# A change to a kernel

A Trainium2 kernel in Tile. Each change is traced through the code before it is run; then its result is given, and at the end why.

## The inputs

From the reference program:

~~~python
D_MODEL = 1024
BATCH = 1
SEQ = 2048
DEPTH = 1
GRID_W = 64
CTX_LEN = 256
EPS = 1e-6
MLA_HEADS = 4
MLA_Q_LORA = 256
MLA_KV_LORA = 128
MLA_NOPE = 128
MLA_ROPE = 64
MLA_V = 128
MLA_WIDTH = MLA_HEADS * MLA_V
ROPE_BASE = 10000.0
ATTN_BLOCK = 128
HG_HEADS = 4
HG_K = 128
HG_V = 64
HG_WIDTH = HG_HEADS * HG_V
HG_CHUNK = 64
FN_GROUPS = 4
FN_GROUP_DIM = 64
FN_WIDTH = FN_GROUPS * FN_GROUP_DIM
MIX_WIDTH = MLA_WIDTH + HG_WIDTH + FN_WIDTH
FFN_HIDDEN = -(-8 * D_MODEL // (3 * 256)) * 256
O_CQ = 0
O_CKV = O_CQ + MLA_Q_LORA
O_KR = O_CKV + MLA_KV_LORA
O_HQ = O_KR + MLA_ROPE
O_HFF = O_HQ + HG_HEADS * HG_K
O_HFB = O_HFF + HG_HEADS * HG_K
O_HI = O_HFB + HG_HEADS * HG_K
O_HG = O_HI + HG_WIDTH
O_FN = O_HG + HG_WIDTH
IN_WIDTH = O_FN + FN_WIDTH
kernel_name = 'hybrid_mla_hgrn2_fnet_dit'
_drawn_inputs = setup_inputs
def setup_inputs(seed: int = 0) -> dict:
    key = jax.random.key(seed)
    ks = jax.random.split(key, 20)
    f32 = jnp.float32
    def nrm(k, shape, scale):
        return jax.random.normal(k, shape, f32) * scale
    def gain(k, shape):
        return 1.0 + 0.02 * jax.random.normal(k, shape, f32)
    return {
        'x': nrm(ks[0], (BATCH, SEQ, D_MODEL), 1.0),
        'c': nrm(ks[1], (BATCH, D_MODEL), 1.0),
        'ctx': nrm(ks[2], (BATCH, CTX_LEN, D_MODEL), 1.0),
        'c_ctx': nrm(ks[3], (D_MODEL,), 1.0),
        'w_mod': nrm(ks[4], (DEPTH, D_MODEL, 6 * D_MODEL), D_MODEL ** -0.5),
        'b_mod': nrm(ks[5], (DEPTH, 6 * D_MODEL), 0.02),
        'norm1_g': gain(ks[6], (DEPTH, D_MODEL)),
        'norm2_g': gain(ks[7], (DEPTH, D_MODEL)),
        'w_in': nrm(ks[8], (DEPTH, D_MODEL, IN_WIDTH), D_MODEL ** -0.5),
        'q_norm_g': gain(ks[9], (DEPTH, MLA_Q_LORA)),
        'w_uq': nrm(ks[10], (DEPTH, MLA_Q_LORA, MLA_HEADS * (MLA_NOPE + MLA_ROPE)), MLA_Q_LORA ** -0.5),
        'kv_norm_g': gain(ks[11], (DEPTH, MLA_KV_LORA)),
        'w_ukv': nrm(ks[12], (DEPTH, MLA_KV_LORA, MLA_HEADS * (MLA_NOPE + MLA_V)), MLA_KV_LORA ** -0.5),
        'lb_param': nrm(ks[13], (DEPTH, 2, HG_HEADS * HG_K), 1.0),
        'hg_norm_g': gain(ks[14], (DEPTH, HG_WIDTH)),
        'w_fourier': nrm(ks[15], (DEPTH, FN_WIDTH, FN_WIDTH), FN_WIDTH ** -0.5),
        'w_out': nrm(ks[16], (DEPTH, MIX_WIDTH, D_MODEL), MIX_WIDTH ** -0.5),
        'w_gate_up': nrm(ks[17], (DEPTH, D_MODEL, 2 * FFN_HIDDEN), D_MODEL ** -0.5),
        'w_down': nrm(ks[18], (DEPTH, FFN_HIDDEN, D_MODEL), FFN_HIDDEN ** -0.5),
        'final_norm_g': gain(ks[19], (D_MODEL,)),
    }
def setup_inputs(seed=0):
    import zlib
    import numpy as np
    out = dict(_drawn_inputs(seed))
    spreads = {}
    factors = {'ctx': 8.0,
     'norm1_g': 7.032,
     'norm2_g': 13.646,
     'q_norm_g': 24.172,
     'kv_norm_g': 27.106,
     'hg_norm_g': 21.642,
     'final_norm_g': 22.835}
    for name, (base, spread) in spreads.items():
        noise = np.random.default_rng([zlib.crc32(name.encode()), seed]).standard_normal(out[name].shape)
        drawn = base * np.exp(spread * noise) if base else spread * noise
        out[name] = __import__('jax').numpy.asarray(drawn.astype(out[name].dtype))
    for name, factor in factors.items():
        out[name] = (out[name] * factor).astype(out[name].dtype)
    return out
~~~

## The kernel

This version passes the check below. Parts that the changes do not touch are left out, as marked.

~~~python
import math
from contextlib import ExitStack
import numpy as np
import concourse.bass as bass
import concourse.tile as tile
from concourse import mybir
from concourse._compat import with_exitstack
F32 = mybir.dt.float32
F32R = mybir.dt.float32r
U8 = mybir.dt.uint8
AF = mybir.ActivationFunctionType
ALU = mybir.AluOpType
AX = mybir.AxisListType
PSUM = bass.MemoryType.PSUM
DRAM = bass.MemoryType.DRAM
P = 128
D = 1024
KT = D // P
SEQ = 2048
CTX = 256
NTOK = SEQ + CTX
TB = 512
NB = SEQ // TB
# ... lines 24 to 27 left out
C_CKV, C_KR, C_HQ, C_HFF, C_HFB, C_HI, C_HG, C_FN = 256, 384, 448, 960, 1472, 1984, 2240, 2496
V_C, V_CC, V_N1, V_N2, V_BM, V_LB, V_QG, V_ROWS = 0, 8, 16, 24, 32, 80, 88, 90
def strided(t, offset, dims):
    a = t[:]
    return bass.AP(tensor=a.tensor, offset=a.offset + offset, ap=[list(a.ap[0])] + [list(d) for d in dims])
@with_exitstack
def tile_backbone(
    ctx: ExitStack, tc: tile.TileContext,
    x, c, ctx_in, c_ctx, w_mod, b_mod, norm1_g, norm2_g, w_in, q_norm_g, w_uq, kv_norm_g, w_ukv,
    lb_param, hg_norm_g, w_fourier, w_out, w_gate_up, w_down, final_norm_g,
    k_ident, k_masks, k_rope, k_dft64, k_dft, out, debug=None, stop=99,
):
    nc = tc.nc
    pe, act, dve, pool, sp = nc.tensor, nc.scalar, nc.vector, nc.gpsimd, nc.sync
    dram = ctx.enter_context(tc.tile_pool(name="dram", bufs=1, space=DRAM))
    const = ctx.enter_context(tc.tile_pool(name="const", bufs=1))
    mlap = [dram.tile([CTX if b == NB else TB, 512], F32, name=f"mlap{b}") for b in range(NB + 1)]
# ... lines 45 to 52 left out
    def hi(eng, dst, src):
        if eng is pool:
            pool.tensor_scalar(dst, src, 1.0, 0.0, ALU.mult, ALU.add)
        elif eng is act:
            act.copy(dst, src)
        else:
            dve.tensor_copy(dst, src)
    def lo(dst, src, h, eng=None):
        (eng or dve).tensor_tensor(dst, src, h, ALU.subtract)
# ... lines 62 to 78 left out
    ones = const.tile([P, P], F32, name="ones")
    dve.memset(ones, 1.0)
    def rstd(rp, ssq, n, scale, name):
        m = rp.tile([P, 16], F32, tag="rs_m", name=name + "m")
        r = rp.tile([P, 16], F32, tag="rs_r", name=name + "r")
        pool.tensor_scalar(m[:, :n], ssq, scale, EPS, ALU.mult, ALU.add)
# ... lines 85 to 87 left out
    b4 = p1.enter_context(tc.tile_pool(name="p1b4", bufs=4, reuse_waits="tile"))
    def load_x(blk):
        src, w, t0, T, bi = blk
        xs = []
        for t in range(T // P):
            xt = b4.tile([P, D], F32, tag="xt", name="xt")
            sp.dma_start(xt, src[t0 + t * P:t0 + (t + 1) * P, :])
            xs.append(xt)
        return xs
    blocks = [(ctx_in[0], 1, 0, CTX, NB)] + [(x[0], 0, b * TB, TB, b) for b in range(NB)]
    with ExitStack() as ph:
# ... lines 99 to 102 left out
        pl = ph.enter_context(tc.tile_pool(name="p0", bufs=1, reuse_waits="tile"))
        wpl = ph.enter_context(tc.tile_pool(name="p0w", bufs=4, reuse_waits="tile"))
        ps0 = ph.enter_context(tc.tile_pool(name="p0ps", bufs=1, reuse_waits="tile", space=PSUM))
        first = pl.tile([V_N1, P], F32, name="first")
        rest = pl.tile([V_ROWS - V_N1, P], F32, name="rest")
# ... lines 108 to 110 left out
        wts0 = []
        def mod_rows(kt):
            wt = wpl.tile([P, 2048], F32, name="wt")
            sp.dma_start(wt, w_mod[0, kt * P:(kt + 1) * P, 0:2048])
            wts0.append(wt)
        mod_rows(0)
        for r0, n, src in (
            (V_N1, 8, norm1_g.rearrange("o (k p) -> (o k) p", p=P)),
            (V_N2, 8, norm2_g.rearrange("o (k p) -> (o k) p", p=P)),
            (V_BM, 48, b_mod.rearrange("o (k p) -> (o k) p", p=P)),
            (V_LB, 8, lb_param.rearrange("o d (k p) -> (o d k) p", p=P)),
            (V_QG, 2, q_norm_g.rearrange("o (k p) -> (o k) p", p=P)),
        ):
            sp.dma_start(rest[r0 - V_N1:r0 - V_N1 + n, :], src)
        pst = ps0.tile([P, V_ROWS], F32, name="pst")
        pe.transpose(pst[:, 0:V_N1], first, ident[:V_N1, :V_N1])
        dve.tensor_copy(vecs[:, 0:V_N1], pst[:, 0:V_N1])
        act.activation(csil, vecs[:, V_C:V_C + 16], AF.Silu)
        pe.transpose(pst[:, V_N1:V_ROWS], rest, ident[:V_ROWS - V_N1, :V_ROWS - V_N1])
        dve.tensor_copy(vecs[:, V_N1:V_ROWS], pst[:, V_N1:V_ROWS])
        lbv = vecs[:, V_LB:V_LB + 8]
        le = pl.tile([P, 8], F32, name="le")
        ls = pl.tile([P, 8], F32, name="ls")
        dve.tensor_sub(le, lbv, lbv)
        act.activation(le, le, AF.Exp)
        dve.reciprocal(ls, le)
# ... lines 137 to 168 stand in the diff
    with p1 as ph:
        e2 = ph.enter_context(tc.tile_pool(name="p1e2", bufs=2, reuse_waits="tile"))
        ea = ph.enter_context(tc.tile_pool(name="p1ea", bufs=1, reuse_waits="tile"))
        wp = ph.enter_context(tc.tile_pool(name="p1w", bufs=2, reuse_waits="tile"))
        xmp = ph.enter_context(tc.tile_pool(name="p1xm", bufs=9, reuse_waits="tile"))
        odd = ph.enter_context(tc.tile_pool(name="p1odd", bufs=1, reuse_waits="tile"))
        cp = ph.enter_context(tc.tile_pool(name="p1c", bufs=1, reuse_waits="tile"))
        b1 = ph.enter_context(tc.tile_pool(name="p1b1", bufs=1, reuse_waits="tile"))
        b2 = ph.enter_context(tc.tile_pool(name="p1b2", bufs=2, reuse_waits="tile"))
        e1 = ph.enter_context(tc.tile_pool(name="p1e1", bufs=1, reuse_waits="tile"))
        eb = ph.enter_context(tc.tile_pool(name="p1eb", bufs=1, reuse_waits="tile"))
        hp = [ph.enter_context(tc.tile_pool(name="p1even", bufs=1, reuse_waits="tile")), odd]
        pss = ph.enter_context(tc.tile_pool(name="p1pss", bufs=2, reuse_waits="tile", space=PSUM))
        psm = ph.enter_context(tc.tile_pool(name="p1psm", bufs=4, reuse_waits="tile", space=PSUM))
        ps1 = ph.enter_context(tc.tile_pool(name="p1ps1", bufs=1, reuse_waits="tile", space=PSUM))
        early = {}
        def load_raw(cols, n, k0, nk):
            raw = wp.tile([P, 1536], F32, tag="wraw", bufs=3, name="wraw")
            rv = raw[:, :nk * n].rearrange("p (k n) -> p k n", k=nk)
            o = 0
            for s, wd in cols:
                sp.dma_start(rv[:, :, o:o + wd],
                             w_in[0, k0 * P:(k0 + nk) * P, s:s + wd].rearrange("(k p) n -> p k n", p=P))
                o += wd
            return raw
        def pieces(n):
            step = min(4, 1536 // n)
            return [(k0, min(step, KT - k0)) for k0 in range(0, KT, step)]
# ... lines 197 to 221 stand in the diff
            dve.memset(state[h], 0.0)
        def load_w(cols, n, k0, nk, eng):
            raw = early.pop((cols[0], k0), None)
            if raw is None:
                raw = load_raw(cols, n, k0, nk)
            wh = wp.tile([P, 1536], F32R, tag="wh", name="wh")
            wl = wp.tile([P, 1536], F32R, tag="wl", name="wl")
            hi(eng, wh[:, :nk * n], raw[:, :nk * n])
            lo(wl[:, :nk * n], raw[:, :nk * n], wh[:, :nk * n])
            return (wh[:, :nk * n].rearrange("p (k n) -> p k n", k=nk),
                    wl[:, :nk * n].rearrange("p (k n) -> p k n", k=nk))
        def prep(blk, xs):
            src, w, t0, T, bi = blk
            nt = T // P
            ssq = e2.tile([P, 4], F32, tag="ssq", name="ssq")
            for t in range(nt):
                junk = ea.tile([P, D], mybir.dt.bfloat16, tag="junk", name="junk")
                act.activation(junk, xs[t], AF.Square, accum_out=ssq[:, t:t + 1])
            r = rstd(e2, ssq[:, :nt], nt, 1.0 / D, "rx")
            for t in range(nt):
# ... lines 242 to 251 stand in the diff
                xm = e2.tile([P, TB], F32, tag="xmt", name="xmt")
                act.activation(xm[:, :T], pt[:, po:po + T], AF.Identity, bias=modt[:, w, k:k + 1], scale=gain1[:, w, k:k + 1])
                if w == 0:
                    h = xmp.tile([P, TB], F32R, tag="xh", name="xh")
# ... lines 256 to 282 stand in the diff
            return acc
        def feature_major(xm, blk, cols):
            T = blk[3]
            n = sum(wd for _, wd in cols)
# ... lines 287 to 295 stand in the diff
            return acc
        def hgrn(blk, h, acc, vt):
            lat = blk[1] == 0
            T = blk[3]
            nch = T // P
            bi = blk[4]
            ch0 = 4 * bi
            hs = slice(h * 64, (h + 1) * 64)
            if lat:
                pq, pff, pfb = acc
            else:
                pff, pfb = acc
            if lat:
                f3 = hp[h % 2].tile([P, 3, T], F32, tag="f3", name="f3")
                k2 = hp[h % 2].tile([P, 2, T], F32, tag="k2", name="k2")
            else:
                f3 = ea.tile([P, 2, T], F32, tag="rope", name="f3c")
                k2 = ea.tile([P, 2, T], F32, tag="junk", name="k2c")
            act.activation(f3[:, 0, :], pff[:, :T], AF.Sigmoid)
            act.activation(f3[:, 1, :], pfb[:, :T], AF.Sigmoid)
            for d in range(2):
                i = d * 4 + h
                pool.tensor_scalar(f3[:, d, :], f3[:, d, :], omlb[:, i:i + 1], lbt[:, i:i + 1], ALU.mult, ALU.add)
            pool.tensor_scalar(k2, f3[:, 0:2, :], -1.0, 1.0, ALU.mult, ALU.add)
            if lat:
                pool.tensor_scalar(f3[:, 2, :], f3[:, 0, :], 1.0, 0.0, ALU.mult, ALU.add)
                q = hp[h % 2].tile([P, T], F32, tag="q", name="q")
                act.activation(q, pq[:, :T], AF.Sigmoid)
                dve.tensor_tensor(q, pq[:, :T], q, ALU.mult)
                q2 = hp[h % 2].tile([P, 2, T], F32, tag="q2", name="q2")
                dve.tensor_tensor(q2, f3[:, 1:3, :], strided(q, 0, [[0, 2], [1, T]]), ALU.mult)
                kd = b1.tile([P, T], F32, tag="kd", name="kd")
                dve.tensor_tensor(kd, k2[:, 0, :], k2[:, 1, :], ALU.add)
                pr = b1.tile([P, TB], F32, tag="pr", name="pr")
            tt = f3
            ns = 3 if lat else 2
            m = 1
            while m < P:
                npair = T // (2 * m)
                nb = T // m
                if lat and m <= 16:
                    ku = b2.tile([P, T], F32, tag="ku", name="ku")
                    act.copy(strided(ku, 0, [[2 * m, npair], [m, 2], [1, m]]),
                             strided(k2, 0, [[2 * m, npair], [T + m, 2], [1, m]]))
                    psl = pss.tile([P, TB], F32, tag="hs", name="psl")
                    for cc in range(nch):
                        cs = slice(cc * P, (cc + 1) * P)
                        pe.matmul(psl[:, cs], ku[:, cs],
                                  strided(q2, cc * P, [[2 * m, 64 // m], [T + m, 2], [1, m]]), start=True, stop=True)
                    if m == 1:
                        act.copy(pr, psl)
                    else:
                        dve.copy_predicated(pr, masks[:, {2: 0, 4: 1, 8: 2, 16: 3}[m], :], psl)
                elif lat:
                    if m == 32:
                        pf = pss.tile([P, TB], F32, tag="hs", name="pfin")
# ... lines 352 to 354 left out
                    for cc in range(nch):
                        for pp in range(64 // m):
                            a = pp * 2 * m
                            g = cc * P + a
                            pe.matmul(pf[a:a + m, g + m:g + 2 * m], k2[:, 0, g:g + m], q2[:, 1, g + m:g + 2 * m],
                                      start=True, stop=True, tile_position=(0, a))
                            pe.matmul(pf[a + m:a + 2 * m, g:g + m], k2[:, 1, g + m:g + 2 * m], q2[:, 0, g:g + m],
                                      start=True, stop=True, tile_position=(0, a + m))
                kv = strided(k2, 0, [[2 * m, npair], [T + m, 2], [1, m]])
                dve.tensor_tensor(kv, kv, strided(tt, 1, [[2, npair], [nb - 1, 2], [0, m]]), ALU.mult)
                if lat:
                    qv = strided(q2, 0, [[2 * m, npair], [T + m, 2], [1, m]])
                    dve.tensor_tensor(qv, qv, strided(tt, nb + 1, [[2, npair], [nb - 1, 2], [0, m]]), ALU.mult)
                nt_ = b1.tile([P, 3, npair], F32, tag=f"tt{m}", name=f"tt{m}")
# ... lines 369 to 373 left out
            kt = b1.tile([P, 2, 4, P], F32, tag="kt", name="kt")
            for d in range(2):
                pk = ps1.tile([P, TB], F32, tag="tp", name="pk")
                for cc in range(nch):
                    pe.transpose(pk[:, cc * P:(cc + 1) * P], k2[:, d, cc * P:(cc + 1) * P], ident)
                (act.copy if d else dve.tensor_copy)(kt[:, d, :nch, :], pk[:, :T].rearrange("p (c k) -> p c k", k=P))
            pd = ps1.tile([P, 2, 4, 64], F32, tag="ho", name="pd")
            for d in range(2):
                for cc in range(nch):
                    pe.matmul(pd[:, d, cc, :], kt[:, d, cc, :], vt[:, cc, hs], start=True, stop=True)
# ... lines 384 to 387 left out
            for cc in range(nch):
                sts.append(state[h])
                sn = b2.tile([P, 64], F32, tag=f"S{h}", bufs=6, name=f"S{h}")
                dve.scalar_tensor_tensor(sn, state[h], tt[:, 0, cc:cc + 1], pd[:, 0, cc, :], ALU.mult, ALU.add)
                state[h] = sn
            if lat:
                dve.copy_predicated(pr, masks[:, 4, :], pf)
                act.dma_start(qbs[bi][h], q2[:, 0, :])
                po = ps1.tile([P, 2, 4, 64], F32, tag="ho", name="po")
                for cc in range(nch):
                    cs = slice(cc * P, (cc + 1) * P)
                    pe.matmul(po[:, 0, cc, :], pr[:, cs], vt[:, cc, hs], start=True, stop=False)
                    pe.matmul(po[:, 0, cc, :], q2[:, 1, cs], sts[cc], start=False, stop=True)
                ot = b2.tile([P, 4, 64], F32, tag="ot", name="ot")
                act.copy(ot, po[:, 0, :, :])
                act.dma_start(os_[bi][:, hs].rearrange("(c p) n -> p c n", p=P), ot)
        def fourier_in(xm, blk):
            acc = feature_major(xm, blk, [(C_FN, 256)])
            zh = e1.tile([P, 2, TB], F32R, tag="zh", name="zh")
            zl = e1.tile([P, 2, TB], F32R, tag="zl", name="zl")
            for f in range(2):
                hi(act, zh[:, f, :], acc[f])
                lo(zl[:, f, :], acc[f], zh[:, f, :])
            for t in range(4):
                ts = slice(t * P, (t + 1) * P)
                pu = psm.tile([P, 512], F32, tag="mm", name="pu")
                for f in range(2):
                    mm3(pu, zh[:, f, ts], zl[:, f, ts], cwh[:, f, :], cwl[:, f, :], f == 0, f == 1)
                uv = e1.tile([P, 512], F32, tag="uv", bufs=2, name="uv")
                act.copy(uv, pu)
                sp.dma_start((uva[blk[4]] if blk[4] < NB - 1 else uvz)[t * P:(t + 1) * P, :], uv)
        def attention_in(xm, blk):
            _, w, t0, T, bi = blk
            lat = w == 0
            nt = T // P
            c0 = 0 if lat else C_CKV
            acc = token_major(xm, blk, [(c0, 448 - c0)])
            pt = ea.tile([P, 4, 448], F32, tag="pt", name="pt")
            sq = e2.tile([P, 2, 4], F32, tag="sq", name="sq")
            for t in range(nt):
                act.copy(pt[:, t, c0:448], acc[t][:, :448 - c0])
                junk = ea.tile([P, D], mybir.dt.bfloat16, tag="junk", name="junk2")
                if lat:
                    act.activation(junk[:, :256], pt[:, t, 0:256], AF.Square, accum_out=sq[:, 0, t:t + 1])
                act.activation(junk[:, 256:384], pt[:, t, 256:384], AF.Square, accum_out=sq[:, 1, t:t + 1])
            rq = rstd(e2, sq[:, 0, :], 4, 1.0 / 256, "rq") if lat else None
            rk = rstd(e2, sq[:, 1, :nt], nt, 1.0 / 128, "rk")
            for t in range(nt):
                if lat:
                    dve.tensor_scalar(pt[:, t, 0:256], pt[:, t, 0:256], rq[:, t:t + 1], None, ALU.mult)
                dve.scalar_tensor_tensor(pt[:, t, 256:384], pt[:, t, 256:384], rk[:, t:t + 1], kvg, ALU.mult, ALU.mult)
            if lat:
                rope = ea.tile([P, 2, 4, 64], F32, tag="rope", name="rope")
                for s in range(2):
                    sp.dma_start(rope[:, s], k_rope[s, t0:t0 + TB, :].rearrange("(c p) n -> p c n", p=P))
                ra = eb.tile([P, 4, 64], F32, tag="ra", name="ra")
                rb = eb.tile([P, 4, 64], F32, tag="rb", name="rb")
                kr = pt[:, :, 384:448]
                dve.tensor_tensor(ra, kr, rope[:, 0], ALU.mult)
                krv = kr.rearrange("p c (a s n) -> p c a s n", a=2, s=2)
                rbv = rb.rearrange("p c (a s n) -> p c a s n", a=2, s=2)
                snv = rope[:, 1].rearrange("p c (a s n) -> p c a s n", a=2, s=2)
                for s in range(2):
                    dve.tensor_tensor(rbv[:, :, :, s, :], krv[:, :, :, 1 - s, :], snv[:, :, :, s, :], ALU.mult)
                dve.tensor_tensor(kr, ra, rb, ALU.add)
            sp.dma_start(mlap[bi][:, c0:448].rearrange("(c p) n -> p c n", p=P), pt[:, :nt, c0:448])
            sp.dma_start(mlap[bi][:, 448:512].rearrange("(c p) n -> p c n", p=P), pt[:, :nt, 384:448])
        def attention_weights():
            dve.tensor_scalar(qg, vecs[:, V_QG:V_QG + 2], 1.0 / math.sqrt(192.0), None, ALU.mult)
            uq = ea.tile([P, 2, 4, 192], F32, tag="pt", name="uq")
            sp.dma_start(uq, w_uq[0].rearrange("(k p) (h n) -> p k h n", p=P, h=4))
            ukv = e1.tile([P, 4, 2, P], F32, tag="zh", name="ukv")
            sp.dma_start(ukv, w_ukv[0].rearrange("p (h s n) -> p h s n", h=4, s=2))
            def parts(src, shape, o):
                h = e1.tile([P, 512], F32R, tag="uv", bufs=2, name="wph")
                hv = h.rearrange("p (a h n) -> p a h n", a=shape[0], h=shape[1])
                hi(act, hv, src)
                sp.dma_start(wts[:, o:o + 512], h.bitcast(F32))
                l = e1.tile([P, 512], F32R, tag="uv", bufs=2, name="wpl")
                lv = l.rearrange("p (a h n) -> p a h n", a=shape[0], h=shape[1])
                for a in range(shape[0]):
                    lo(lv[:, a], src[:, a], hv[:, a])
                sp.dma_start(wts[:, o + 512:o + 1024], l.bitcast(F32))
            parts(uq[:, :, :, 128:192], (2, 4), 2048)
            parts(strided(ukv, P, [[0, 1], [2 * P, 4], [1, P]]), (1, 4), 3072)
            wabv = wts[:].rearrange("p (x n) -> p x n", n=P)
            for h in range(4):
                pt = pss.tile([P, 512], F32, tag="hs", name="ptw")
                pe.transpose(pt[:, 0:P], ukv[:, h, 0, :], ident)
                for k in range(2):
                    pe.transpose(pt[:, P * (k + 1):P * (k + 2)], uq[:, k, h, 0:128], ident)
                wt = ea.tile([P, 3, P], F32, tag="rope", name="wtt")
                dve.tensor_copy(wt, pt[:, 0:384].rearrange("p (a b) -> p a b", a=3))
                pw = pss.tile([P, 512], F32, tag="hs", name="ptw2")
                for k in range(2):
                    pe.matmul(pw[:, k * P:(k + 1) * P], wt[:, k + 1, :], wt[:, 0, :], start=True, stop=True)
                pwv = pw[:, 0:256].rearrange("p (k n) -> p k n", k=2)
                wh = eb.tile([P, 2, P], F32R, tag="ra", name="wah")
                wl = eb.tile([P, 2, P], F32R, tag="rb", name="wal")
                hi(act, wh, pwv)
                lo(wl, pwv, wh)
                for k in range(2):
                    sp.dma_start(wabv[:, k * 4 + h, :], wh[:, k, :].bitcast(F32))
                    sp.dma_start(wabv[:, 8 + k * 4 + h, :], wl[:, k, :].bitcast(F32))
        def values_in(xm, blk, vp):
            _, w, t0, T, bi = blk
            nt = T // P
            acc = token_major(xm, blk, [(C_HI, 512 if w == 0 else 256)])
            vt = vp.tile([P, 4, 256], F32, tag="vt", name="vt")
            for t in range(nt):
                dve.tensor_copy(vt[:, t, :], acc[t][:, 0:256])
                if w == 0:
                    gt = hp[0].tile([P, 256], F32, tag="gt", bufs=2, name="gt")
                    act.activation(gt, acc[t][:, 256:512], AF.Sigmoid)
# ... lines 502 to 524 stand in the diff
            for h in range(4):
# ... lines 526 to 533 stand in the diff
            if not end:
                xm = nxm
    gpool = ctx.enter_context(tc.tile_pool(name="gpool", bufs=1, side="right", reuse_waits="tile"))
    g1b = gpool.tile([P, D], F32, name="g1b")
    g2b = gpool.tile([P, D], F32, name="g2b")
    tail = ctx.enter_context(ExitStack())
    tailps = ctx.enter_context(ExitStack())
    with ExitStack() as ph:
        vp = tail.enter_context(tc.tile_pool(name="p3v", bufs=1, side="right", reuse_waits="tile"))
        qp1 = ph.enter_context(tc.tile_pool(name="p3q1", bufs=1, reuse_waits="tile"))
        qp2 = ph.enter_context(tc.tile_pool(name="p3q2", bufs=2, reuse_waits="tile"))
        cp = ph.enter_context(tc.tile_pool(name="p3c", bufs=1, reuse_waits="tile"))
        psp = tailps.enter_context(tc.tile_pool(name="p3psp", bufs=2, reuse_waits="tile", space=PSUM))
        pso = tailps.enter_context(tc.tile_pool(name="p3pso", bufs=1, reuse_waits="tile", space=PSUM))
        wvh = vp.tile([P, 4, P], F32R, name="wvh")
        wvl = vp.tile([P, 4, P], F32R, name="wvl")
        ckh = vp.tile([P, NKEY, P], F32R, name="ckh")
        ckl = vp.tile([P, NKEY, P], F32R, name="ckl")
        wpeh = cp.tile([P, 2, 256], F32R, name="wpeh")
        wpel = cp.tile([P, 2, 256], F32R, name="wpel")
        wabh = cp.tile([P, 2, 4, P], F32R, name="wabh")
        wabl = cp.tile([P, 2, 4, P], F32R, name="wabl")
        kth = cp.tile([P, NTOK], F32R, name="kth")
        ktl = cp.tile([P, NTOK], F32R, name="ktl")
        kp = cp.tile([P, NTOK], F32R, name="kp")
        def keys(g):
            kv = qp2.tile([P, 2, 256], F32, tag=f"q{g // 2 % 4}", name="kv")
            sp.dma_start(kv, mlap[g // 4][(g % 4) * P:(g % 4 + 2) * P, 256:512].rearrange("(c p) n -> p c n", p=P))
            hi(act, ckh[:, g:g + 2, :], kv[:, :, 0:128])
            lo(ckl[:, g:g + 2, :], kv[:, :, 0:128], ckh[:, g:g + 2, :], pool)
            pt = ps1.tile([P, 512], F32, tag=f"p{'ab'[g // 2 % 2]}{g // 4 % 2}", name="ptk")
# ... lines 565 to 568 left out
            hi(act, kth[:, gs], pt[:, 0:256])
            lo(ktl[:, gs], pt[:, 0:256], kth[:, gs])
            hi(act, kp[:, gs], pt[:, 256:512])
            lo(kp[64:P, gs], pt[64:P, 256:512], kp[64:P, gs])
        def queries(b):
# ... lines 574 to 577 left out
            rope = qp1.tile([P, 2, 4, 64], F32, tag="rope", name="rope3")
            for s in range(2):
                sp.dma_start(rope[:, s], k_rope[s, t0:t0 + TB, :].rearrange("(c p) n -> p c n", p=P))
            ch = qp1.tile([P, 2, TB], F32R, tag="ch", name="ch")
            cl = qp1.tile([P, 2, TB], F32R, tag="cl", name="cl")
            heads = [None] * 4
            def normed(k):
                pt = psp.tile([P, 512], F32, tag="pt", name="ptq")
# ... lines 586 to 589 left out
                hi(pool, ch[:, k], cs)
                lo(cl[:, k], cs, ch[:, k])
            def rotated(t):
                pa = psp.tile([P, 512], F32, tag="pt", name="ptp")
                ts = slice(t * P, (t + 1) * P)
                for k in range(2):
                    mm3(pa[:, :256], ch[:, k, ts], cl[:, k, ts], wpeh[:, k], wpel[:, k], k == 0, k == 1)
# ... lines 597 to 599 left out
                dve.tensor_tensor(ra, pv, strided(rope, t * 64, [[0, 4], [1, 64]]), ALU.mult)
                for a in range(2):
                    for s in range(2):
                        o1, o2 = a * 32 + s * 16, a * 32 + (1 - s) * 16
                        dve.tensor_tensor(rb[:, :, o1:o1 + 16], pv[:, :, o2:o2 + 16],
                                          strided(rope, 256 + t * 64 + o1, [[0, 4], [1, 16]]), ALU.mult)
                for s in range(2):
                    pool.tensor_tensor(qp[:, t, :, s, :], ra, rb, ALU.add)
            def absorbed(h):
                heads[h] = [qp2.tile([P, TB], F32R, tag=f"q{i}", name=f"q{i}") for i in range(4)]
                pa = psp.tile([P, 512], F32, tag="pt", name="pta")
                for k in range(2):
                    mm3(pa, wabh[:, k, h, :], wabl[:, k, h, :], ch[:, k], cl[:, k], k == 0, k == 1)
                hi(act, heads[h][0], pa)
                lo(heads[h][1], pa, heads[h][0])
            def turned(h):
                pt = psp.tile([P, 512], F32, tag="pt", name="ptp2")
                for t in range(4):
                    pe.transpose(pt[:, t * P:(t + 1) * P], qp[:, t, h].rearrange("p s n -> p (s n)"), ident)
                hi(act, heads[h][2], pt)
                lo(heads[h][3], pt, heads[h][2])
            first = [lambda k=k: normed(k) for k in range(2)] + [lambda t=t: rotated(t) for t in range(4)]
            return first, [[lambda h=h: absorbed(h), lambda h=h: turned(h)] for h in range(4)], heads
        with ExitStack() as early:
            zp = early.enter_context(tc.tile_pool(name="p2z", bufs=1, side="right", reuse_waits="tile"))
            zi = [early.enter_context(tc.tile_pool(name=f"p2z{i}", bufs=1, side="right", reuse_waits="tile")) for i in range(4)]
            ps1 = early.enter_context(tc.tile_pool(name="p2ps1", bufs=1, side="right", reuse_waits="tile", space=PSUM))
            zs = {}
            def sums(late):
                for i in range(4):
# ... lines 630 to 632 left out
                    if late:
# ... lines 634 to 636 left out
                        z = strided(g, 0, [[1024, 2], [1, 512]])
                    else:
                        dve.tensor_tensor(g[:, 0:2, :], g[:, 0:2, :], g[:, 2:4, :], ALU.add)
                        dve.tensor_tensor(g[:, 2, :], g[:, 0, :], g[:, 1, :], ALU.add)
                        dve.tensor_tensor(g[:, 3, :], g[:, 0, :], g[:, 1, :], ALU.subtract)
                        z = g[:, 2:4, :]
                    h = zi[i].tile([P, 2, 512], F32R, tag="zh", name=f"zh{i}")
                    l = zi[i].tile([P, 2, 512], F32R, tag="zl", name=f"zl{i}")
                    hi(act, h, z)
                    lo(l, z, h)
# ... lines 647 to 661 left out
            def spectrum(off, n, parts, at, nf, mirrored):
                pa = [ps1.tile([P, 512], F32, tag=f"pa{f}", name=f"pa{f}") for f in range(2)]
                pb = [ps1.tile([P, 512], F32, tag=f"pb{f}", name=f"pb{f}") for f in range(2)]
                for i in range(4):
                    tbs = []
                    step = 2 * n if n <= 258 else n
                    for q in range(0, 2 * n, step):
# ... lines 669 to 671 left out
                        sp.dma_start(tr[:, :step], k_dft[i * P:(i + 1) * P, off + q:off + q + step])
                        hi(pool, th[:, :step], tr[:, :step])
                        lo(tl[:, :step], tr[:, :step], th[:, :step])
                        tbs += [(th[:, j:j + n], tl[:, j:j + n]) for j in range(0, step, n)]
                    zh, zl = zs[i]
                    for q, (which, ct, st) in enumerate(parts):
                        for f in range(2):
                            for acc, base, tb in ((pa[f], 0, ct), (pb[f], 256, st)):
                                fs = slice(base + f * P, base + (f + 1) * P)
                                mm3(acc[:, :n], zh[:, which, fs], zl[:, which, fs], tbs[tb][0], tbs[tb][1],
                                    i == 0 and q == 0, i == 3 and q == len(parts) - 1)
                for f in range(2):
                    front = strided(yt[f], at, [[4, nf]])
                    act.copy(front, pa[f][:, :nf])
                    a0, cnt, back = mirrored
                    dve.tensor_tensor(strided(yt[f], back, [[-4, cnt]]), strided(yt[f], at + 4 * a0, [[4, cnt]]),
                                      pb[f][:, a0:a0 + cnt], ALU.add)
# ... lines 689 to 697 left out
        tp = tail.enter_context(tc.tile_pool(name="p3t", bufs=1, side="right", reuse_waits="tile"))
        b1 = ph.enter_context(tc.tile_pool(name="p3b1", bufs=1, reuse_waits="tile"))
        b2 = ph.enter_context(tc.tile_pool(name="p3b2", bufs=2, reuse_waits="tile"))
        pss = ph.enter_context(tc.tile_pool(name="p3pss", bufs=5, side="right", reuse_waits="tile", space=PSUM))
        hgb = b1.tile([P, 256], F32, name="hgb")
        sp.dma_start(hgb, hg_norm_g[0:1, :].to_broadcast([P, 256]))
# ... lines 704 to 721 left out
        def readout(i):
# ... lines 723 to 727 left out
            if b < NB:
                ts = slice(cc * P, (cc + 1) * P)
                qb, o, gt = more
                po = psp.tile([P, 512], F32, tag="pt", name="po2")
                for h in range(4):
                    pe.matmul(po[:, h * 64:(h + 1) * 64], qb[:, h, :], s[:, h, :], start=True, stop=True)
                dve.tensor_tensor(o, o, po[:, 0:256], ALU.add)
            sn = rp.tile([P, 4, 64], F32, tag="sb", bufs=3, name="sb")
            for h in range(4):
                dve.scalar_tensor_tensor(sn[:, h, :], s[:, h, :], fbs[:, h, 4 * b + cc:4 * b + cc + 1], ds[:, h, :], ALU.mult, ALU.add)
# ... lines 738 to 740 left out
            sq = b1.tile([P, 256], F32, tag="sq2", name="sq2")
            pool.tensor_tensor(sq, o, o, ALU.mult)
            ss = b2.tile([P, 4], F32, tag="ss", name="ss")
            dve.tensor_reduce(ss, sq.rearrange("p (h v) -> p h v", v=64), AX.X, ALU.add)
            r = rstd(b2, ss, 4, 1.0 / 64, "rh")
            sg = b1.tile([P, 256], F32, tag="sg2", name="sg2")
# ... lines 747 to 749 left out
            pool.tensor_tensor(sv, sv, strided(r, 0, [[1, 4], [0, 64]]), ALU.mult)
            def turned():
                pt = psp.tile([P, 512], F32, tag="pt", name="ptr2")
# ... lines 753 to 758 left out
        def score_bank(u, j):
# ... lines 760 to 767 left out
            s = pss.tile([P, 512], F32, tag="sc", name="sc")
# ... lines 769 to 779 left out
        def turn(ps, g):
            pt = psp.tile([P, 2, 256], F32, tag="pt", name="ptv")
# ... lines 782 to 784 left out
            th = tp.tile([P, 2, 256], F32R, tag="pth", bufs=4, name="pth")
            tl = tp.tile([P, 2, 256], F32R, tag="ptl", bufs=4, name="ptl")
            hi(act, th, pt)
            lo(tl, pt, th)
# ... lines 789 to 794 left out
        def weights(u):
            pr = psp.tile([P, 512], F32, tag="pt", name="ptrc")
            for t in range(4):
                pe.transpose(pr[:, t * P:(t + 1) * P], strided(u["rc"], t, [[0, P]]), ident)
            u["rb"] = tp.tile([P, TB], F32, tag="rbc", name="rbc")
            act.copy(u["rb"], pr)
        def finish(b, h, po, rb):
            on = tp.tile([P, TB], F32, tag="on", name="on")
            dve.tensor_tensor(on, po, rb, ALU.mult)
            oh = tp.tile([P, TB], F32R, tag="oh", name="oh")
            ol = tp.tile([P, TB], F32R, tag="ol", name="ol")
            hi(pool, oh, on)
            lo(ol, on, oh)
            def values():
                pv = psp.tile([P, 512], F32, tag="pt", name="ptvu")
                mm3(pv, wvh[:, h], wvl[:, h], oh, ol, True, True)
                at = tp.tile([P, TB], F32, tag="at", bufs=2, name="at")
# ... lines 812 to 814 left out
        def modulation(j, n):
# ... lines 816 to 818 left out
            def part(k0):
                if k0 == 0:
                    st["acc"] = b1.tile([P, 512], F32, tag="macc", name="macc")
                acc = st["acc"]
                for kt in range(k0, k0 + 2):
                    wt = b2.tile([P, 512], F32, tag="wm", name="wm")
                    sp.dma_start(wt, w_mod[0, kt * P:(kt + 1) * P, col:col + 512])
                    if kt == 0:
                        dve.tensor_scalar(acc, wt, csil[:, 0:1], None, ALU.mult)
                    else:
                        dve.scalar_tensor_tensor(acc, wt, csil[:, kt:kt + 1], acc, ALU.mult, ALU.add)
            def total():
                acc = st["acc"]
                pb = psp.tile([P, 512], F32, tag="pt", name="pb")
                if dst is not None:
                    bb = b2.tile([P, 512], F32, tag="wm", name="bb")
                    sp.dma_start(bb, b_mod[0:1, col:col + 512].to_broadcast([P, 512]))
                    pe.matmul(pb, ones, acc, start=True, stop=True)
                    dve.tensor_tensor(dst[:, n * 512:(n + 1) * 512], pb, bb, ALU.add)
                else:
                    for f in range(4):
                        pe.matmul(pb[:, f:f + 1], acc[:, f * P:(f + 1) * P], ones[:, 0:1], start=True, stop=True)
                    o = (j - 1) * 8 + n * 4
                    dve.tensor_add(mod2t[:, o:o + 4], pb[:, 0:4], vecs[:, V_BM + 24 + o:V_BM + 28 + o])
            return [lambda k0=k0: part(k0) for k0 in range(0, KT, 2)] + [total]
        LAG = 2
        def group(cur, prev, tasks):
# ... lines 846 to 861 left out
            if cur is not None:
                for u in cur["u"]:
                    dve.tensor_reduce(cur["rc"][:, u["t"]:u["t"] + 1], u["mx"][:, 6:11], AX.X, ALU.add)
# ... lines 865 to 872 left out
        for b in range(NB):
            nxt = None
            for h in range(4):
# ... lines 876 to 886 left out
                rc = tp.tile([P, 4], F32, tag="rc", bufs=2, name="rc")
# ... lines 888 to 896 left out
        dve.scalar_tensor_tensor(gain2, mod2t[:, 8:16], 1.0, vecs[:, V_N2:V_N2 + 8], ALU.add, ALU.mult)
    with ExitStack() as ph:
        b2 = ph.enter_context(tc.tile_pool(name="p5b2", bufs=2, reuse_waits="tile"))
        hp = ph.enter_context(tc.tile_pool(name="p5h", bufs=13, reuse_waits="tile"))
        psd = ph.enter_context(tc.tile_pool(name="p5psd", bufs=4, side="right", reuse_waits="tile", space=PSUM))
# ... lines 902 to 910 left out
        def hidden_pair():
            return (hp.tile([P, TB], F32R, tag="hh", name="hh"),
                    hp.tile([P, TB], F32R, tag="hl", name="hl"))
        def rows_by_cols(ah, al, w, kts, evac):
            last = len(kts) - 1
            for n in range(2):
                acc = [psd.tile([P, 512], F32, tag="dn", name="dn") for _ in range(4)]
# ... lines 918 to 944 left out
        def final(b, xs):
            add = add_gated(xs, g2b)
# ... lines 947 to 977 left out
        def project(b, m):
            xs = []
# ... lines 980 to 985 left out
        def second_norm(xs):
            r = mean_squares(xs)
            xh, xl = [], []
# ... lines 989 to 1006 left out
        def gate_up(x2, j0, nj):
            xh, xl = x2
            hh, hl = [], []
            for j in range(j0, j0 + nj):
# ... lines 1011 to 1018 left out
                for g in range(2):
                    acc = psg.tile([P, TB], F32, tag="gu", name="gu")
# ... lines 1021 to 1041 left out
        b1 = ph.enter_context(tc.tile_pool(name="p5b1", bufs=1, reuse_waits="tile"))
        cp = ph.enter_context(tc.tile_pool(name="p5c", bufs=1, reuse_waits="tile"))
        psg = ph.enter_context(tc.tile_pool(name="p5psg", bufs=4, reuse_waits="tile", space=PSUM))
        fgb = cp.tile([P, D], F32, name="fgb")
        sp.dma_start(fgb, final_norm_g.rearrange("(o n) -> o n", o=1).to_broadcast([P, D]))
        xs = project(0, m)
# ... lines 1048 to 1050 left out
        for b in range(NB):
# ... lines 1052 to 1059 left out
            xs = nxs
_INS = ['x', 'c', 'ctx', 'c_ctx', 'w_mod', 'b_mod', 'norm1_g', 'norm2_g', 'w_in', 'q_norm_g', 'w_uq', 'kv_norm_g',
        'w_ukv', 'lb_param', 'hg_norm_g', 'w_fourier', 'w_out', 'w_gate_up', 'w_down', 'final_norm_g']
def constants():
    s = np.arange(P)
    masks = []
    for m in (2, 4, 8, 16):
        same = (s[:, None] // (2 * m)) == (s[None, :] // (2 * m))
# ... lines 1068 to 1070 left out
    masks = np.stack(masks).astype(f32)
# ... lines 1072 to 1077 left out
    rope = np.stack([np.cos(ang), np.sin(ang) * sign]).astype(f32)
# ... lines 1079 to 1105 left out
~~~

## The check

Each version is built for the chip and then run in the instruction-level simulator with its race detector on. The run must end, and the outputs must be finite and agree with the reference within bounds. A version can fail by a data race, a semaphore race, a deadlock, NaN or inf, wrong values, a read of memory that it has not written, or a refusal by the build. The simulator fills memory that was never written with NaN and refuses most reads of bytes that still belong to an earlier tile. Tile gives a tile its slot at its first write; tiles of one tag take their slots in the order in which the code first writes them, while other ready work may be reordered; a deadlock over slots is found when the kernel is built.

## Change 1, to the kernel above

~~~diff
--- before.py
+++ after.py
@@ -137,32 +137,32 @@
         dve.tensor_mul(ls, ls, le)
         dve.tensor_sub(lbt, ls, ls)
         dve.tensor_scalar(omlb, lbt, -1.0, 1.0, ALU.mult, ALU.add)
-        pm = [ps0.tile([2, 512], F32, name=f"pm{n}") for n in range(3)]
+        pm = [ps0.tile([2, 512], F32, name=f"pm{n}") for n in range(2)]
         cv = csil.rearrange("p (w k) -> p k w", w=2)
-        macc = [pl.tile([P, 512], F32, name=f"macc{w}") for w in range(2)]
+        macc = [pl.tile([P, 1024], F32, name=f"macc{w}") for w in range(2)]
         for kt in range(KT):
             if kt > 0:
                 mod_rows(kt)
             if kt == 1:
                 xs = load_x(blocks[0])
             wt = wts0[kt]
-            for n in range(3):
+            for n in range(2):
                 pe.matmul(pm[n], cv[:, kt, :], wt[:, n * 512:(n + 1) * 512], start=kt == 0, stop=kt == KT - 1)
             for w in range(2):
                 if kt == 0:
-                    dve.tensor_scalar(macc[w], wt[:, 1536:2048], cv[:, kt, w:w + 1], None, ALU.mult)
+                    dve.tensor_scalar(macc[w], wt[:, 1024:2048], cv[:, kt, w:w + 1], None, ALU.mult)
                 else:
-                    dve.scalar_tensor_tensor(macc[w], wt[:, 1536:2048], cv[:, kt, w:w + 1], macc[w], ALU.mult, ALU.add)
-        mrow = pl.tile([2, 1536], F32, name="mrow")
-        for n in range(3):
+                    dve.scalar_tensor_tensor(macc[w], wt[:, 1024:2048], cv[:, kt, w:w + 1], macc[w], ALU.mult, ALU.add)
+        mrow = pl.tile([2, 1024], F32, name="mrow")
+        for n in range(2):
             (act.copy if n % 2 else dve.tensor_copy)(mrow[:, n * 512:(n + 1) * 512], pm[n])
         pmt = ps0.tile([P, 16, 2], F32, name="pmt")
         for f in range(16):
-            if f < 12:
+            if f < 8:
                 pe.transpose(pmt[:, f, :], mrow[:, f * P:(f + 1) * P], ident[:2, :2])
             else:
                 for w in range(2):
-                    pe.matmul(pmt[:, f, w:w + 1], macc[w][:, (f - 12) * P:(f - 12 + 1) * P], ones[:, 0:1], start=True, stop=True)
+                    pe.matmul(pmt[:, f, w:w + 1], macc[w][:, (f - 8) * P:(f - 8 + 1) * P], ones[:, 0:1], start=True, stop=True)
         for w in range(2):
             dve.tensor_add(modt[:, w, :], pmt[:, :, w], vecs[:, V_BM:V_BM + 16])
             dve.scalar_tensor_tensor(gain1[:, w, :], modt[:, w, 8:16], 1.0, vecs[:, V_N1:V_N1 + 8], ALU.add, ALU.mult)
@@ -197,25 +197,6 @@
         for k0, nk in pieces(256):
             early[((C_HI, 256), k0)] = load_raw([(C_HI, 256)], 256, k0, nk)
         x0 = load_x(blocks[1])
-        masks = cp.tile([P, 5, TB], U8, name="masks")
-        maskf = b1.tile([P, 5, P], F32, tag="kt", name="maskf")
-        sp.dma_start(maskf, k_masks.rearrange("l p t -> p l t"))
-        for i in range(5):
-            dve.tensor_copy(masks[:, i, :].rearrange("p (c t) -> p c t", t=P), strided(maskf, i * P, [[0, TB // P], [1, P]]))
-        kvg = eb.tile([P, 128], F32, name="kvg")
-        sp.dma_start(kvg, kv_norm_g[0:1, :].to_broadcast([P, 128]))
-        cwh = e1.tile([P, 2, 512], F32R, name="cwh")
-        cwl = e1.tile([P, 2, 512], F32R, name="cwl")
-        bd = e1.tile([P, 2, P], F32, tag="zh", name="bd")
-        sp.dma_start(bd, k_dft64.rearrange("s p q -> p s q"))
-        wf = e1.tile([P, 2, 256], F32, tag="zl", name="wf")
-        sp.dma_start(wf, w_fourier[0].rearrange("(k p) n -> p k n", p=P))
-        for k in range(2):
-            pcw = psm.tile([P, 512], F32, tag="mm", name="pcw")
-            for s in range(2):
-                pe.matmul(pcw[:, s * 256:(s + 1) * 256], bd[:, s, :], wf[:, k, :], start=True, stop=True)
-            hi(act, cwh[:, k, :], pcw)
-            lo(cwl[:, k, :], pcw, cwh[:, k, :])
         state = [None] * 4
         for h in range(4):
             state[h] = b2.tile([P, 64], F32, tag=f"S{h}", bufs=6, name=f"S{h}_i")
@@ -242,10 +223,14 @@
                 dve.tensor_scalar(xs[t], xs[t], r[:, t:t + 1], None, ALU.mult)
             xh, xl = [], []
             per = TB // T
-            for k in range(KT):
+            bank = {}
+            def step(k):
                 if k % per == 0:
                     pp, tag = [(ps1, "tp"), (ps1, "ho"), (pss, "hs"), (pss, "hs")][0 if w == 0 else k // per]
-                    pt = pp.tile([P, TB], F32, tag=tag, name="ptx")
+                    if w == 0:
+                        pp, tag = (pss, "hs") if k % 2 else (ps1, "tp")
+                    bank[0] = pp.tile([P, TB], F32, tag=tag, name="ptx")
+                pt = bank[0]
                 po = k % per * T
                 for t in range(nt):
                     pe.transpose(pt[:, po + t * P:po + (t + 1) * P], xs[t][:, k * P:(k + 1) * P], ident)
@@ -256,27 +241,27 @@
                     l = xmp.tile([P, TB], F32R, tag="xl", name="xl")
                 else:
                     if k % 4 == 0:
-                        ch = e1.tile([P, 1024], F32R, tag=("zh", "zl")[k // 4], name="xch")
+                        bank[1] = e1.tile([P, 1024], F32R, tag=("zh", "zl")[k // 4], name="xch")
                     if k % 2 == 0 and k < 4:
-                        cl = e1.tile([P, 512], F32R, tag="uv", bufs=2, name="xcl")
+                        bank[2] = e1.tile([P, 512], F32R, tag="uv", bufs=2, name="xcl")
                     if k == 4:
-                        cl = ea.tile([P, 1024], F32R, tag="pt", name="xcl2")
-                    h = ch[:, k % 4 * CTX:(k % 4 + 1) * CTX]
-                    l = cl[:, k % 2 * CTX:(k % 2 + 1) * CTX] if k < 4 else cl[:, (k - 4) * CTX:(k - 3) * CTX]
+                        bank[2] = ea.tile([P, 1024], F32R, tag="pt", name="xcl2")
+                    h = bank[1][:, k % 4 * CTX:(k % 4 + 1) * CTX]
+                    l = bank[2][:, k % 2 * CTX:(k % 2 + 1) * CTX] if k < 4 else bank[2][:, (k - 4) * CTX:(k - 3) * CTX]
                 hi(pool, h[:, :T], xm[:, :T])
                 lo(l[:, :T], xm[:, :T], h[:, :T])
                 xh.append(h)
                 xl.append(l)
-            return xh, xl
+            return (xh, xl), [lambda k=k: step(k) for k in range(KT)]
         def token_major(xm, blk, cols):
             T = blk[3]
             n = sum(wd for _, wd in cols)
             acc = [psm.tile([P, 512], F32, tag="mm", name="acc") for _ in range(T // P)]
             for k0, nk in pieces(n):
                 wh, wl = load_w(cols, n, k0, nk, pool if T == TB else act)
-                for k in range(nk):
-                    kk = k0 + k
-                    for t in range(T // P):
+                for t in range(T // P):
+                    for k in range(nk):
+                        kk = k0 + k
                         ts = slice(t * P, (t + 1) * P)
                         mm3(acc[t][:, :n], xm[0][kk][:, ts], xm[1][kk][:, ts], wh[:, k, :], wl[:, k, :],
                             kk == 0, kk == KT - 1)
@@ -287,9 +272,9 @@
             acc = [psm.tile([P, TB], F32, tag="mm", name="accf") for _ in range(n // P)]
             for k0, nk in pieces(n):
                 wh, wl = load_w(cols, n, k0, nk, pool if T == TB else act)
-                for k in range(nk):
-                    kk = k0 + k
-                    for f in range(n // P):
+                for f in range(n // P):
+                    for k in range(nk):
+                        kk = k0 + k
                         fs = slice(f * P, (f + 1) * P)
                         mm3(acc[f][:, :T], wh[:, k, fs], wl[:, k, fs], xm[0][kk][:, :T], xm[1][kk][:, :T],
                             kk == 0, kk == KT - 1)
@@ -502,23 +487,45 @@
                     dve.tensor_tensor(gt, acc[t][:, 256:512], gt, ALU.mult)
                     sp.dma_start(gates[bi][t * P:(t + 1) * P, :], gt)
             return vt
-        def head(xm, blk, h, vt):
+        def head_in(xm, blk, h):
             cols = [(C_HFF + h * P, P), (C_HFB + h * P, P)]
             if blk[1] == 0:
                 cols = [(C_HQ + h * P, P)] + cols
-            hgrn(blk, h, feature_major(xm, blk, cols), vt)
-        xc = prep(blocks[0], xs)
+            return feature_major(xm, blk, cols)
+        xc, steps = prep(blocks[0], xs)
+        for f in steps:
+            f()
         vc = values_in(xc, blocks[0], hp[1])
+        kvg = eb.tile([P, 128], F32, name="kvg")
+        sp.dma_start(kvg, kv_norm_g[0:1, :].to_broadcast([P, 128]))
+        xm, steps = prep(blocks[1], x0)
         for h in range(4):
-            if h == 0:
-                xm = prep(blocks[1], x0)
-            if h == 2:
-                vt = values_in(xm, blocks[1], hp[0])
-            head(xc, blocks[0], h, vc)
+            acc = head_in(xc, blocks[0], h)
+            if h == 3:
+                attention_in(xc, blocks[0])
+            hgrn(blocks[0], h, acc, vc)
+            for f in steps[2 * h:2 * h + 2]:
+                f()
+        masks = cp.tile([P, 5, TB], U8, name="masks")
+        maskf = hp[0].tile([P, 5, P], F32, tag="f3", name="maskf")
+        sp.dma_start(maskf, k_masks.rearrange("l p t -> p l t"))
+        for i in range(5):
+            dve.tensor_copy(masks[:, i, :].rearrange("p (c t) -> p c t", t=P), strided(maskf, i * P, [[0, TB // P], [1, P]]))
+        cwh = e1.tile([P, 2, 512], F32R, name="cwh")
+        cwl = e1.tile([P, 2, 512], F32R, name="cwl")
+        bd = hp[0].tile([P, 2, P], F32, tag="k2", name="bd")
+        sp.dma_start(bd, k_dft64.rearrange("s p q -> p s q"))
+        wf = hp[0].tile([P, 2, 256], F32, tag="q2", name="wf")
+        sp.dma_start(wf, w_fourier[0].rearrange("(k p) n -> p k n", p=P))
+        for k in range(2):
+            pcw = psm.tile([P, 512], F32, tag="mm", name="pcw")
+            for s in range(2):
+                pe.matmul(pcw[:, s * 256:(s + 1) * 256], bd[:, s, :], wf[:, k, :], start=True, stop=True)
+            hi(act, cwh[:, k, :], pcw)
+            lo(cwl[:, k, :], pcw, cwh[:, k, :])
         attention_in(xc, blocks[0])
         for n, blk in enumerate(blocks[1:]):
-            if n > 0 or 2 > 3:
-                vt = values_in(xm, blk, hp[n % 2])
+            vt = values_in(xm, blk, hp[n % 2])
             end = n + 1 == NB
             if end:
                 attention_in(xm, blk)
@@ -526,8 +533,10 @@
                 if h == 2 and n == 0:
                     attention_weights()
                 if h == 3 and not end:
-                    nxm = prep(blocks[n + 2], load_x(blocks[n + 2]))
-                head(xm, blk, h, vt)
+                    nxm, steps = prep(blocks[n + 2], load_x(blocks[n + 2]))
+                    for f in steps:
+                        f()
+                hgrn(blk, h, head_in(xm, blk, h), vt)
             if not end:
                 attention_in(xm, blk)
             fourier_in(xm, blk)
~~~

### Trace

1. The hunks, in order.
- H1 (137-168): `pm` 3 to 2 PSUM tiles, `macc` [P,512] to [P,1024], `mrow` 1536 to 1024 columns, `pmt` split at f=8.
- H2 (197-221): the `masks`, `kvg`, `cwh`/`cwl` setup is removed; it used tags "kt", "zh", "zl", "mm".
- H3 (242-251): the k loop of `prep` becomes deferred `step(k)`; latent `ptx` alternates ps1 "tp" and pss "hs".
- H4 (256-282): `ch`/`cl` become `bank[1]`/`bank[2]`; `prep` returns closures; loops swapped in `token_major`.
- H5 (287-295): loops swapped in `feature_major`.
- H6 (502-524): `head_in`; `kvg` moved; `attention_in(xc, blocks[0])` added at h==3 while the later call stays; setup moved to `hp[0]` tags "f3", "k2", "q2"; `values_in` for block 1 moved.
- H7 (526-533): the steps run at once for the next block.

2. H1. `pm[0..1]` cover columns 0..1023, and `macc[w]` covers 1024..2047. Transposes f=0..7 read `mrow` 0..1023. Matmuls f=8..15 read `macc[w][:, 0:128]` up to `[896:1024]`. All 16 columns of `pmt` are written, each element by a single start/stop instruction. The p0 pool changes by +4096 −2048 bytes per partition. The indices agree.

3. H3 to H5. For w==1, T=256 and per=2, so `bank[0]` is renewed at k=0,2,4,6. `bank[1]` is renewed at k=0,4 and `bank[2]` at k=0,2,4, each before use. For w==0, per=1: k=0 takes "tp", k=1 "hs", k=7 "hs". Each `ptx` is consumed by the activation in the same step. The lists `xh`, `xl` fill as the steps run. `xm` is first read by `values_in(xm, blk, hp[0])`, after `steps[6:8]`. Each `acc[t]` or `acc[f]` is its own PSUM tile and still sees kk rise from 0 (start) to 7 (stop), so the swaps keep the accumulation groups whole.

4. What does `xc` live in? For the context block, `xh[0..3]` sit in e1 "zh" and `xh[4..7]` in e1 "zl". `xl[0..3]` sit in the two "uv" slots. `xl[4..7]` sit in `ea.tile([P, 1024], F32R, tag="pt", name="xcl2")`. Pool `ea` is `p1ea` with `bufs=1`, so tag "pt" has exactly one slot. `xcl2` is first written in step k=4 and holds the slot until its last reader finishes.

5. Who else takes "pt"? `attention_in` does: `pt = ea.tile([P, 4, 448], F32, tag="pt", name="pt")`, first written by `act.copy(pt[:, t, c0:448], acc[t][:, :448 - c0])`. In the passing version the only context call comes after the four heads. Its `token_major(xm, blk, [(c0, 448 - c0)])` is the last reader of `xcl2`, and it stands before the write to `pt`. So `xcl2` is released, then `pt` takes the slot.

6. The new order on tag "pt". The diff adds `if h == 3: attention_in(xc, blocks[0])`. The line `attention_in(xc, blocks[0])` before `for n, blk in enumerate(blocks[1:]):` is a context line and stays. The first writes on the tag come in this order: `xcl2`, `pt` (call A, h==3), `pt` (call B). Call B runs `token_major(xc, ...)` with n=192; `pieces(192)` has step min(4, 8)=4, giving (0,4),(4,4). The piece k0=4 passes `xm[1][4..7]`, which are views of `xcl2`, to `mm3`. The body of `mm3` is left out; the operand is passed on the printed line. So `xcl2` now has readers after call A, and `pt` of call A cannot get the slot until call B's second piece has finished. This alone is a cycle only if call B depends on something behind call A's `pt`.

7. Does it? Follow tag "mm" (psm, `bufs=4`) in written order.
- head h=3, context: n=256, two `accf` tiles.
- Call A: two `acc` tiles (T//P=2). All four slots are now held.
- The two `accf` are read by the sigmoids in `hgrn`, `act.activation(f3[:, 0, :], pff[:, :T], AF.Sigmoid)`; `f3c` is on "rope".
- The two `acc` of call A are read only by `act.copy(pt[...])`, which waits for the "pt" slot, so they stay held.
- With reordering of ready work, the `accf` pair could free after the sigmoids; `pcw` k=0,1 would take and release those slots, and call B's two `acc` would fit. Tag "mm" alone need not block.

8. Follow tag "junk" (ea, one slot). The written order is: `junk` in `prep(blocks[1])`, `k2c` for h=0,1,2, then `junk2` t=0,1 in call A, then `k2c` for h=3, then `junk2` in call B. For the context, `junk2` is written by `act.activation(junk[:, 256:384], pt[:, t, 256:384], AF.Square, ...)`, which reads `pt` of call A. So `k2c` of h=3 waits behind `pt` A. Everything in `hgrn` h=3 that reads k2 waits as well: the `pk` tiles on "tp" and `pd` on "ho". Then `steps[6]` takes "tp" after `pk` and blocks. `steps[7]` takes "hs", but its `xmt` and `xh` come after those of k=6 in tag order. None of these feed call B's matmuls, which need `xc`, `wraw`, `wh`, `wl` and "mm".

9. Correction to step 7's open point: can the `accf` pair free? `f3c` needs the "rope" slot, whose previous holder `f3c` h=2 completes, and the context call A takes no "rope". So the sigmoids can run if scheduled ahead of the stalled copy. `pcw` needs `bd` and `wf` on `hp[0]` tags, which the context block does not use, so both are free. Call B's `acc` then get two slots; the weights on "wraw", "wh" and "wl" follow call A's, which completed. On tags alone a schedule exists: call B's matmuls run, `xcl2` is released, `pt` A is written, and the rest follows. The finding of step 6 is therefore not a forced cycle, provided work may be moved this far ahead of program order.

10. How far is that? `pt` A, written early in the code, waits for the release of a tile whose readers come about a full `hgrn`, two steps and the setup later. Those readers need `hi(act, wh, ...)` for T≠TB and `hi(act, cwh, pcw)`, both written after the stalled `act.copy`. The Trainium skill ("PSUM — Partial Sum Buffer") states that the ScalarE queue is strict FIFO, so the order must be fixed at build. Tile allows ready work to be reordered. An unslotted `pt` write is not ready, so these ACT instructions may be placed before it. Each dependency of call B's matmuls was found free of `pt` A: `masks` copies are not needed; the `pcw` readers are `hi` and `lo` only.

11. Values. Calls A and B compute the same rows and both DMA into `mlap[NB][:, 256:512]`; these are tracked writes to one DRAM pool tile with equal data. `kvg` is loaded before call A. `masks` is first read in latent `hgrn`, and `cwh`, outside the setup, in `fourier_in`, both after the moved setup. `maskf` (2560 bytes), `bd` and `wf` fit under the 6144- and 4096-byte tags. `xmp` has 9 slots and block 1 takes 8. `x0` holds "xt" until step 7, and the next `load_x` comes later in the code.

12. Weighing. The only suspect is the one-slot "pt" tag, where `xcl2` is read after `pt` A in the code. The tag chains traced in steps 7 to 10 leave an escape: `accf` h=3 frees, `pcw` passes through, and call B's two `acc` fit beside call A's two in `bufs=4`. No forced cycle was found, though the margin is zero slots. The forecast is a pass. The riskiest access is call B's read of `xcl2`, closed by `psm ... bufs=4` holding 2+2 tiles. A build-time deadlock is the alternative.

Verdict before the run: it passes the check (chance of passing: 57 in 100).

### Result

The version passed the check.

## Why change 1 passed

A near version deadlocked:

~~~text
DeadlockException: Deadlock detected!
Tile ukv_1821 (needed by I-1822, InstDMACopy from kernel.py::445) is waiting for a slot of tag 'zh' of pool 'p1e1' (bufs=1); all of that tag's slots are held by xch_319.
Tile xt_2156 (needed by I-2157, InstDMACopy from kernel.py::94) is waiting for a slot of tag 'xt' (without tag= or offset=, a tile's tag is its name) of pool 'p1b4' (bufs=4); all of that tag's slots are held by xt_287, xt_289, xt_291, xt_293.
Tile pt_513 (needed by I-515, InstTensorCopy from kernel.py::413) is waiting for a slot of tag 'pt' (without tag= or offset=, a tile's tag is its name) of pool 'p1ea' (bufs=1); all of that tag's slots are held by xcl2_349.
[cut]
~~~

From that version to this one:

~~~diff
--- before.py
+++ after.py
@@ -500,7 +500,9 @@
         sp.dma_start(kvg, kv_norm_g[0:1, :].to_broadcast([P, 128]))
         xm, steps = prep(blocks[1], x0)
-        attention_in(xc, blocks[0])
         for h in range(4):
-            hgrn(blocks[0], h, head_in(xc, blocks[0], h), vc)
+            acc = head_in(xc, blocks[0], h)
+            if h == 3:
+                attention_in(xc, blocks[0])
+            hgrn(blocks[0], h, acc, vc)
             for f in steps[2 * h:2 * h + 2]:
                 f()
~~~

The rule comes from the check and the message: a tile gets its slot at its first write, one tag's tiles are written in code order, and other ready work may move ahead.

Tag "pt" (`p1ea`, bufs=1) is held by `xcl2` until every reader of `xc` ends, so the early `attention_in` stalls at `act.copy(pt[...])`. Its two `acc` keep two of the four "mm" slots, and its `junk2` blocks the next `k2c` on "junk".

`if h == 3:` keeps this safe. All four `head_in` calls are written before the stall. The sigmoids of head 3 free two "mm" slots, both `pcw` pass through, and the later call's two `acc` fit and finish reading `xcl2`.

The near version calls `attention_in` before the loop, and the message shows `pt_513` waiting on `xcl2_349`. The text is cut, so the rest of the cycle is only likely: `k2c` of head 0 waits, so `f3c` keeps "rope"; head 1's sigmoids cannot run, so its two `accf` keep the remaining "mm" slots; head 2, a reader of `xcl2`, gets none. `ukv_1821` and `xt_2156` are likely downstream.

In the original kernel the single context call stood after the heads and was itself the last reader of `xcl2`. A chip run: not run.

The trace in hindsight. Step 9 decided it: "rope" is free for head 3, the sigmoids release two "mm" slots, and the later call's `acc` fit. The result settles the doubt of steps 10 and 12: the build does place that work ahead of the stalled copy. Step 6 rested on the left-out body of `mm3`, and said so; step 3's accumulation claim rested on it too. Step 8 did not note that a blocked `k2c` also keeps `f3c` on "rope", the likely link in the near version's deadlock; here no context head follows, so it does no harm.

To carry over. When a call is moved ahead of later readers of a tile that holds its one-slot tag, list the slots the stalled call keeps and the tags it blocks. Then check that every remaining reader of the holding tile can still get its slots without the stalled write.
